# A change to a kernel

A Trainium2 kernel in raw Bass for eight cores. Each change is traced through the code before it is run; then its result is given, and at the end why.

## The inputs

From the reference program:

~~~python
D_MODEL = 2048
BATCH = 2
SEQ = 4096
DEPTH = 4
PLE_DIM = 256
ATTN_WIDTH = D_MODEL // 2
POOL_WIDTH = D_MODEL - ATTN_WIDTH
HEAD_DIM = 64
N_HEADS = ATTN_WIDTH // HEAD_DIM
N_KV_HEADS = max(1, N_HEADS // 8)
KV_GROUP = N_HEADS // N_KV_HEADS
WINDOW = 128
BLOCK = WINDOW
POOL_WINDOWS = (2, 4, 8, 16)
N_POOL_GROUPS = len(POOL_WINDOWS)
POOL_GROUP_DIM = POOL_WIDTH // N_POOL_GROUPS
REL_BUCKETS = 32
REL_MAX_DIST = 128
LN_EPS = 1e-5
DEEPNORM_ALPHA = (2.0 * DEPTH) ** 0.25
DEEPNORM_BETA = (8.0 * DEPTH) ** -0.25
Q_COLS = N_HEADS * HEAD_DIM
KV_COLS = N_KV_HEADS * HEAD_DIM
SPLIT_SIZES = (Q_COLS, KV_COLS, KV_COLS, ATTN_WIDTH, POOL_WIDTH, POOL_WIDTH)
SPLIT_POINTS = tuple(int(c) for c in np.cumsum(SPLIT_SIZES)[:-1])
IN_COLS = int(sum(SPLIT_SIZES))
def setup_inputs(seed: int = 0) -> dict:
    key = jax.random.key(seed)
    ks = jax.random.split(key, 14)
    f32 = jnp.float32
    x = jax.random.normal(ks[0], (BATCH, SEQ, D_MODEL), f32)
    p = jax.random.normal(ks[1], (DEPTH, BATCH, SEQ, PLE_DIM), f32)
    w_in = jax.random.normal(ks[2], (DEPTH, D_MODEL, IN_COLS), f32) * D_MODEL ** -0.5
    b_in = jax.random.normal(ks[3], (DEPTH, IN_COLS), f32) * 0.02
    w_out = jax.random.normal(ks[4], (DEPTH, D_MODEL, D_MODEL), f32) * (D_MODEL ** -0.5 * DEEPNORM_BETA)
    attn_sinks = jax.random.normal(ks[5], (DEPTH, N_HEADS), f32) * 0.5
    rel_bias = jax.random.normal(ks[6], (REL_BUCKETS, N_HEADS), f32) * 0.1
    w_pool = jax.random.normal(ks[7], (DEPTH, N_POOL_GROUPS, POOL_GROUP_DIM, POOL_GROUP_DIM), f32) * POOL_GROUP_DIM ** -0.5
    pool_scale = 1.0 + 0.1 * jax.random.normal(ks[8], (DEPTH, POOL_WIDTH), f32)
    w_ple = jax.random.normal(ks[9], (DEPTH, PLE_DIM, D_MODEL), f32) * PLE_DIM ** -0.5
    w_gate_ple = jax.random.normal(ks[10], (DEPTH, D_MODEL, D_MODEL), f32) * D_MODEL ** -0.5
    ln_gain = 1.0 + 0.02 * jax.random.normal(ks[11], (DEPTH, D_MODEL), f32)
    ln_bias = 0.02 * jax.random.normal(ks[12], (DEPTH, D_MODEL), f32)
    return {"x": x, "p": p, "w_in": w_in, "b_in": b_in, "w_out": w_out,
            "attn_sinks": attn_sinks, "rel_bias": rel_bias, "w_pool": w_pool,
            "pool_scale": pool_scale, "w_ple": w_ple, "w_gate_ple": w_gate_ple,
            "ln_gain": ln_gain, "ln_bias": ln_bias}
~~~

## The kernel

This version passes the check below. Parts that the changes do not touch are left out, as marked.

~~~python
import math
from contextlib import ExitStack
import numpy as np
import concourse.bass as bass
import concourse.mybir as mybir
from concourse.bass_utils import run_bass_kernel_spmd
F32 = mybir.dt.float32
BF16 = mybir.dt.bfloat16
U8 = mybir.dt.uint8
I32 = mybir.dt.int32
AF = mybir.ActivationFunctionType
ALU = mybir.AluOpType
AX = mybir.AxisListType
ESZ = {F32: 4, BF16: 2, U8: 1, I32: 4}
D = 2048
DC = 16
DEPTH = 4
B, S = 2, 4096
NCORES = 8
CHUNK = 1024
HALO = 512
T = CHUNK + HALO
NBLK = T // 128
KEEP = (NBLK - 1) * 128
ALPHA = (2.0 * DEPTH) ** 0.25
LN_EPS = 1e-5
SPLIT = 7
POOL_WINDOWS = (2, 4, 8, 16)
BIG = 1e30
NA = 34
CHUNK_AT = {"k": 0, "v": 1, "q": 2, "ga": 10, "u": 18, "gp": 26}
C_Q, C_K, C_GA, C_U, C_GP, C_PS, C_GAIN, C_BIAS, NCOL = 0, 8, 9, 17, 25, 33, 41, 57, 73
NSLOT = 5
ARENA_BYTES = 211456
class Arena:
    def __init__(self, tensor, size):
        self.t = tensor
        self.size = size
        self.top = 0
    def alloc(self, nbytes):
        off = (self.top + 31) // 32 * 32
        self.top = off + nbytes
        assert self.top <= self.size, ("SBUF arena overflow", self.top, self.size)
        return off
    def view(self, off, shape, dtype):
        n = int(np.prod(shape)) * ESZ[dtype]
        v = self.t[:, off:off + n].bitcast(dtype)
        if len(shape) == 1:
            return v
        names = "abcde"[:len(shape)]
        pat = "p (" + " ".join(names) + ") -> p " + " ".join(names)
        kw = {names[i]: shape[i] for i in range(len(shape) - 1)}
        return v.rearrange(pat, **kw)
    def new(self, shape, dtype):
        n = int(np.prod(shape)) * ESZ[dtype]
        off = self.alloc(n)
        return self.view(off, shape, dtype)
class Signal:
    def __init__(self, nc, stack, name, keys):
        self.sem = stack.enter_context(nc.semaphore(name))
        self.at = {k: i + 1 for i, k in enumerate(keys)}
        self.n = 0
    def __getitem__(self, key):
        return self.sem, self.at[key]
    def up(self, key):
        self.n += 1
        assert self.at[key] == self.n, key
        return self.sem, 1
class Landing:
    def __init__(self, nc, stack, name):
        self.sem = stack.enter_context(nc.semaphore(name))
        self.n = 0
    def up(self):
        self.n += 1
        return self.sem, 16
    def nth(self, n):
        return self.sem, 16 * n
class Slot:
    def __init__(self, kind, idx):
        self.kind, self.idx = kind, idx
        self.map = []
        self.score, self.turn, self.value = [], [], []
class Pass:
    def __init__(self, l, half):
        self.l, self.half = l, half
        self.b0, self.b1 = (l + 1, SPLIT) if half == "A" else (SPLIT, NBLK)
        self.nb = self.b1 - self.b0
        self.N = 128 * self.nb
        self.hal = 128 if half == "A" else 0
        self.wide = self.hal + self.N
        self.x0 = 128 * (self.b0 - 1)
        self.key0 = 0 if half == "A" else 1
# ... lines 93 to 120 left out
def pool_steps(p):
    return [2 + 2 * (pg + 2) + (2 if p.half == "A" else 0) - (0 if p.half == "A" else 1) for pg in range(4)]
def splits(n):
    return [(a, min(a + 512, n)) for a in range(0, n, 512)]
def build_program(n_layers):
    L = n_layers
    assert L == DEPTH
    nc = bass.Bass("TRN2", target_bir_lowering=False)
    def dram(name, shape, kind="ExternalInput"):
        return nc.dram_tensor(name, list(shape), F32, kind=kind).ap()
# ... lines 131 to 139 left out
    vbias_d = dram("vbias", [128, L * 128])
    bias_d = dram("bias", [128, 16 * 256])
    mask_d = dram("mask", [128, 256])
    flag_d = dram("flag", [128, 8])
# ... lines 144 to 146 left out
    stack = ExitStack()
    arena_t = stack.enter_context(nc.sbuf_tensor("arena", [128, ARENA_BYTES], U8))
    psum_t = stack.enter_context(nc.psum_tensor("psum", [128, 8, 512], F32))
    A = Arena(arena_t, ARENA_BYTES)
    x_off = A.alloc(DC * KEEP * 4)
    X = A.view(x_off, [DC, KEEP], F32)
    rxh = A.alloc(24576)
    rab = A.alloc(24576)
    ET = A.new([16, 256], BF16)
    KT = A.new([7 * 128], BF16)
    VT = A.new([7, 128], BF16)
    WS = A.new([NSLOT, 2048], BF16)
    Q_off = A.alloc(2 * 1280)
    SC = A.new([2, 2, 257], F32)
    PR = A.new([2, 2, 256], BF16)
    PTT = A.new([2, 2, 256], BF16)
    gt_off = A.alloc(5 * 2560)
    u_off = A.alloc(2624)
    t_off = A.alloc(2 * 1344)
    pt_off = A.alloc(2560)
    WE = A.new([2, 256], BF16)
    WP = A.new([512], BF16)
    COLS = A.new([L, NCOL], F32)
    HALF = A.new([L, 24], F32)
    SINK = A.new([L, 8, 2], F32)
    VB = A.new([L, 128], F32)
    FLAG = A.new([8], F32)
    NEGF = A.new([1], F32)
    INVC = A.new([4, 16], F32)
    IDF = A.new([128], F32)
    IDENT = A.new([128], BF16)
    ONEF = A.new([128], F32)
    ONE = A.new([2], BF16)
    NEGM = A.new([2, 2], F32)
    SUM = A.new([2, 2], F32)
    REC = A.new([2, 2], F32)
    UC = A.new([8, 16], F32)
    ST = A.new([16], F32)
    VAR, TMP, RS, MR = (A.new([8], F32) for _ in range(4))
    def ring(s):
        return psum_t[:, 2 * s:2 * s + 2, :].rearrange("p a b -> p (a b)")
    score_bank = psum_t[:, 4:6, :]
    spare_bank = psum_t[:, 4:6, :].rearrange("p a b -> p (a b)")
    turn_bank = psum_t[:, 6, 0:256].bitcast(BF16).rearrange("p (a b) -> p a b", a=2)
    stat_bank = psum_t[:, 6, :]
    value_bank = psum_t[:, 7, :]
    passes = [Pass(l, h) for l in range(L) for h in "AB"]
    first, final = passes[0], passes[-1]
    no = {p: i for i, p in enumerate(passes)}
    def prev(p):
        return passes[no[p] - 1] if no[p] else None
    def xh(p, dc, a, b):
        if p is first:
            return A.view(x_off, [DC, KEEP * 2], BF16)[:, dc, KEEP * 2 - p.wide + a:KEEP * 2 - p.wide + b]
        return A.view(rxh, [DC, p.wide], BF16)[:, dc, a:b]
    def ab(p, j):
        return A.view(rab, [DC, p.N], BF16)[:, j, :]
    def big_tile(p, k):
        if p is first:
            return A.view(gt_off + k * 3072 if k < 4 else rxh, [768], F32)
        return A.view(gt_off + k * 2560, [p.N], F32)
    def gate_a(p, j):
        return big_tile(p, j % 2)
    def th_tile(p):
        return big_tile(p, 2)
    def gate_p(p, jb):
        return big_tile(p, 3 + jb % 2)
    def q_tile(p, j):
        if p is first:
            return A.view(rxh + 3072 + (j % 2) * 1536, [768], BF16)
        return A.view(Q_off + (j % 2) * 1280, [p.N], BF16)
    def u_tile(p):
        return A.view(rxh + 6144 if p is first else u_off, [16 + p.N], F32)
    def t_tile(p, k):
        if p is first:
            return A.view(rxh + 9312 + k * 1600, [400], F32)
        return A.view(t_off + k * 1344, [336], F32)
    def p_tile(p):
        return A.view(rxh + 12544 if p is first else pt_off, [2, p.N], BF16)
    def y_tile(p, k, dch):
        return A.view(gt_off + (k * 3072 if p is first else k * 2560), [2, p.N], BF16)[:, dch % 2, :]
    def diag_tile(q, k):
        return A.view(gt_off + 5120 + k * q.N * 4, [q.N], F32)
    def r_tile(q):
        return A.view(rab + 20480, [q.N], F32)
    def mr_tile(q):
        return A.view(gt_off + 5120, [q.N], F32)
    def diff_tile(p, j):
        return ab(p, 8 + (j + 2 if j < 6 else j))
    def edge_table(p):
        return A.view(rxh + 20480 if p is first else rab + 23552, [2, 256], BF16)
    def xrow(p, d):
        return X[:, d, p.x0:p.x0 + p.N]
# ... lines 240 to 254 left out
    through_no = {k: n for n, k in enumerate(through)}
    def bank(key):
        return ring(through_no[key] % 2) if key in through_no else spare_bank
    def sig(name, keys):
        return Signal(nc, stack, name, list(keys))
# ... lines 260 to 268 left out
    def normed_at(d):
        return [] if d < 2 else [2 * d - 4, 2 * d - 3] if d < 4 else [d]
    chunk_mm = sig("chunk_mm", chunks)
    ple_mm = sig("ple_mm", rows)
    map_mm = sig("map_mm", [(p, jb) for p in passes for jb in range(8)])
    score_mm = sig("score_mm", of_subs)
    turn_mm = sig("turn_mm", of_subs)
    value_mm = sig("value_mm", of_subs)
    stat_mm = sig("stat_mm", rows)
    spread_mm = sig("spread_mm", [(p, k) for p in passes for k in ("r", "mr")])
    k_out = sig("k_out", passes)
    q_out = sig("q_out", [(p, j) for p in passes for j in range(8)])
    u_out = sig("u_out", u_order)
    th_out = sig("th_out", th_users)
    gate_in = sig("gate_in", [k for k in th_users if k[1] != "g"])
    prob_exp = sig("prob_exp", two_heads)
    turn_out = sig("turn_out", of_subs)
    y_hi = sig("y_hi", rows)
    y_sq = sig("y_sq", rows)
    spread_out = sig("spread_out", [(p, k) for p in passes for k in ("r", "mr")])
    ln_out = sig("ln_out", rows)
    init = sig("init", ["one", "onef", "ident", "half0", "half1", "half2", "sink", "negf"])
    table = sig("table", ["et"])
    v_out = sig("v_out", passes)
    carry = sig("carry", [(p, w) for p in passes if p.half == "A" for w in "kv"])
    ple_sum = sig("ple_sum", rows)
    th_done = sig("th_done", th_users)
    pool_step = sig("pool_step", [(p, j, k) for p, j in u_order for k in range(pool_steps(p)[j // 2])])
    b_out = sig("b_out", [(p, jb) for p in passes for jb in range(8)])
# ... lines 298 to 301 left out
    a_out = sig("a_out", of_subs)
# ... lines 303 to 309 left out
    xh_in = {(p, k): Landing(nc, stack, "in_xh%d_%d" % (no[p], k)) for p in passes[:2] for k in range(8)}
    x_in = {(p, k): Landing(nc, stack, "in_x%d_%d" % (no[p], k)) for p in passes[:2] for k in range(4)}
    w_in = [Landing(nc, stack, "in_w%d" % k) for k in range(NSLOT)]
    we_in = [Landing(nc, stack, "in_we%d" % k) for k in range(2)]
    wp_in = Landing(nc, stack, "in_wp")
    pt_in = Landing(nc, stack, "in_pt")
    out_done = Landing(nc, stack, "out")
    NCONST = 6
    def last_sub(p):
        return p, len(p.subs) - 1
    def sub_before(p, n, k=1):
        i = sub_no[p, n] - k
        return of_subs[i] if i >= 0 else None
    def pe_program(pe):
        def free_bank(key):
            n = through_no[key]
            if n < 2:
                return
            p, kind, idx = through[n - 2]
            if kind == "k":
                pe.wait_ge(*k_out[p])
            elif kind == "v":
                pe.wait_ge(*v_out[p])
            elif kind == "q":
                pe.wait_ge(*q_out[p, idx])
            elif kind == "u":
                pe.wait_ge(*u_out[p, idx])
# ... lines 337 to 342 left out
            elif kind == "map":
                pe.wait_ge(*b_out[p, idx])
            elif kind == "o":
                pe.wait_ge(*y_out[p, idx])
            else:
                pe.wait_ge(*spread_out[p, kind])
        def weights(key):
            n = chunk_no[key]
            pe.wait_ge(*w_in[n % NSLOT].nth(n // NSLOT + 1))
            return WS[:, n % NSLOT, :].rearrange("p (a b) -> p a b", a=DC)
        def wide_chunk(p, key, a, b):
            free_bank(key)
            W = weights(key)
            out = bank(key)
            if key[1] == "k" and no[p] >= 2:
                pe.wait_ge(*xh_out[p, DC - 1])
            for dc in range(DC):
                if key[1] == "k" and no[p] < 2 and dc % 2 == 0:
                    pe.wait_ge(*xh_in[p, dc // 2].nth(1))
                for c, d in splits(b - a):
                    mm = pe.matmul(out[:, c:d], lhsT=W[:, dc, :], rhs=xh(p, dc, a + c, a + d), start=(dc == 0), stop=(dc == DC - 1))
            mm.then_inc(*chunk_mm.up(key))
        def v_chunk(p):
            key = (p, "v", 0)
            free_bank(key)
            W = weights(key)
            out = bank(key)
            for i in range(p.wide // 128):
                for dc in range(DC):
                    mm = pe.matmul(out[:, i * 128:(i + 1) * 128], lhsT=xh(p, dc, i * 128, (i + 1) * 128), rhs=W[:, dc, :],
                                   start=(dc == 0), stop=(dc == DC - 1))
            mm.then_inc(*chunk_mm.up(key))
        def out_chunk(p, d):
            key = (p, "o", d)
            free_bank(key)
            W = weights(key)
            out = bank(key)
            order = [8, 9, 10, 11, 12, 13, 0, 1, 2, 3, 4, 5, 6, 14, 15, 7]
            for k, c in enumerate(order):
                if d == 0:
                    if k == 0:
                        pe.wait_ge(*b_out[p, 5])
                    if c == 14:
                        pe.wait_ge(*b_out[p, 7])
                    if c == 0:
                        pe.wait_ge(*a_out[p, 7 * p.nb - 1])
                    if c == 7:
                        for n in p.late:
                            values(p, n)
                        pe.wait_ge(*a_out[last_sub(p)])
                for a, b in splits(p.N):
                    mm = pe.matmul(out[:, a:b], lhsT=W[:, c, :], rhs=ab(p, c)[:, a:b], start=(k == 0), stop=(k == DC - 1))
            mm.then_inc(*chunk_mm.up(key))
        def ple(p, d):
            key = (p, "e", d)
            if d == 0:
                pe.wait_ge(*pt_in.nth(no[p] + 1))
            n = DC * no[p] + d
            pe.wait_ge(*we_in[n % 2].nth(n // 2 + 1))
            free_bank(key)
            W = WE[:, n % 2, :].rearrange("p (a b) -> p a b", a=2)
            for kc in range(2):
                for a, b in splits(p.N):
                    mm = pe.matmul(bank(key)[:, a:b], lhsT=W[:, kc, :], rhs=p_tile(p)[:, kc, a:b], start=(kc == 0), stop=(kc == 1))
            mm.then_inc(*ple_mm.up((p, d)))
        def pool_map(p, jb):
            pg = jb // 2
            W = WP.rearrange("p (a b) -> p a b", a=2)
            key = (p, "map", jb)
            pe.wait_ge(*wp_in.nth(4 * no[p] + pg + 1))
            pe.wait_ge(*pool_step[p, 2 * pg + 1, pool_steps(p)[pg] - 1])
            if key in through_no:
# ... lines 415 to 417 left out
            for kc in range(2):
                for a, b in splits(p.N):
                    mm = pe.matmul(bank(key)[:, a:b], lhsT=W[:, kc, (jb % 2) * 128:(jb % 2 + 1) * 128], rhs=diff_tile(p, 2 * pg + kc)[:, a:b],
                                   start=(kc == 0), stop=(kc == 1))
            mm.then_inc(*map_mm.up((p, jb)))
        def scores(p, n):
            j, i = p.subs[n]
            if n == 0:
                pe.wait_ge(*k_out[p])
                if p.half == "B":
                    pe.wait_ge(*carry[prev(p), "k"])
            pe.wait_ge(*q_out[p, j])
            if sub_before(p, n) is not None:
                pe.wait_ge(*score_in[sub_before(p, n) + (1,)])
            if n == 0 and no[p]:
                pe.wait_ge(*b_out[prev(p), 7])
            for hd in range(2):
                half = slice(64 * hd, 64 * hd + 64)
                mm = pe.matmul(score_bank[:, hd, 0:256], lhsT=q_tile(p, j)[half, i * 128:(i + 1) * 128],
                               rhs=KT[half, i * 128:(i + 2) * 128], start=True, stop=True)
            mm.then_inc(*score_mm.up((p, n)))
        def turns(p, n):
            P = PR[:, sub_no[p, n] % 2]
            pe.wait_ge(*prob_out[p, n, 1])
            if sub_before(p, n) is not None:
                pe.wait_ge(*turn_out[sub_before(p, n)])
            if n == 0 and no[p]:
                pe.wait_ge(*stat_step[prev(p), 0])
            for hd in range(2):
                for kc in range(2):
                    cols = slice(kc * 128, (kc + 1) * 128)
                    mm = pe.transpose(out=turn_bank[:, hd, cols], in_=P[:, hd, cols], identity=IDENT)
            mm.then_inc(*turn_mm.up((p, n)))
        def values(p, n):
            j, i = p.subs[n]
            PT = PTT[:, sub_no[p, n] % 2]
            if n == 0:
                pe.wait_ge(*v_out[p])
                if p.half == "B":
                    pe.wait_ge(*carry[prev(p), "v"])
            pe.wait_ge(*turn_out[p, n])
            if sub_before(p, n) is not None:
                pe.wait_ge(*a_out[sub_before(p, n)])
            for kc in range(2):
                for hd in range(2):
                    half = slice(64 * hd, 64 * hd + 64)
                    mm = pe.matmul(value_bank[half, 0:128], lhsT=VT[:, i + kc, half], rhs=PT[:, hd, kc * 128:(kc + 1) * 128],
                                   start=(kc == 0), stop=(kc == 1))
            mm.then_inc(*value_mm.up((p, n)))
        def stats(p, d):
            pe.wait_ge(*y_sq[p, d])
            if d == 0:
                pe.wait_ge(*turn_out[last_sub(p)])
            for k in range(2):
                for i in range(p.nb):
                    mm = pe.matmul(stat_bank[:, k * p.nb + i:k * p.nb + i + 1], lhsT=y_tile(p, k, d)[:, i * 128:(i + 1) * 128],
                                   rhs=ONE[:, 0:1], start=(d == 0 and k == 0 and i == 0), stop=(d == DC - 1), skip_group_check=True)
            mm.then_inc(*stat_mm.up((p, d)))
        def spread(q, k):
            key = (q, ("r", "mr")[k], 0)
            free_bank(key)
            pe.wait_ge(*stat_step[q, 14 + k])
            for a, b in splits(q.N):
                mm = pe.matmul(bank(key)[:, a:b], lhsT=ONEF, rhs=diag_tile(q, k)[:, a:b], start=True, stop=True)
            mm.then_inc(*spread_mm.up(key[:2]))
        pe.wait_ge(*init["ident"])
        for p in passes:
            q = prev(p)
# ... lines 486 to 515 left out
    def act_program(act):
        def col(p, k):
            return COLS[:, p.l, k:k + 1]
        def gate(p, kind, idx):
            key = (p, kind, idx)
            n = th_no[key]
            tile = gate_a(p, idx) if kind == "ga" else gate_p(p, idx)
            act.wait_ge(*chunk_mm[key])
            if idx > 1:
                act.wait_ge(*(a_out[p, (idx - 1) * p.nb - 1] if kind == "ga" else b_out[p, idx - 2]))
            act.activation(out=tile, in_=bank(key)[:, 0:p.N], func=AF.Identity,
                           bias=col(p, (C_GA if kind == "ga" else C_GP) + idx)).then_inc(*gate_in.up(key))
            if n:
                act.wait_ge(*th_done[th_users[n - 1]])
            act.wait_ge(*gate_in[key])
            act.activation(out=th_tile(p), in_=tile, func=AF.Tanh, scale=0.5).then_inc(*th_out.up(key))
        def tanh(p, d):
            key = (p, "g", d)
            act.wait_ge(*chunk_mm[key])
            act.wait_ge(*th_done[th_users[th_no[key] - 1]])
            act.activation(out=th_tile(p), in_=bank(key)[:, 0:p.N], func=AF.Tanh, scale=0.5).then_inc(*th_out.up(key))
        def spread(q, k):
            name = ("r", "mr")[k]
            act.wait_ge(*spread_mm[q, name])
            act.activation(out=r_tile(q) if k == 0 else mr_tile(q), in_=bank((q, name, 0))[:, 0:q.N],
                           func=AF.Copy).then_inc(*spread_out.up((q, name)))
        def ln_final(q, d):
            act.wait_ge(*ln_sub[q, d])
            act.activation(out=xrow(q, d), in_=xrow(q, d), func=AF.Identity, bias=col(q, C_BIAS + d),
                           scale=col(q, C_GAIN + d)).then_inc(*ln_out.up((q, d)))
        act.wait_ge(*const_in.nth(NCONST))
        act.wait_ge(*init["half2"])
        for p in passes:
            q = prev(p)
            for s in p.slots:
                key = (p, s.kind, s.idx)
                if s.kind == "k":
                    act.wait_ge(*chunk_mm[key])
                    if p.half == "B":
                        act.wait_ge(*carry[q, "k"])
                    elif q is not None:
                        act.wait_ge(*score_mm[last_sub(q)])
                    act.activation(out=KT[:, p.key0 * 128:p.key0 * 128 + p.wide], in_=bank(key)[:, 0:p.wide], func=AF.Identity,
                                   bias=col(p, C_K)).then_inc(*k_out.up(p))
                elif s.kind == "q":
                    act.wait_ge(*chunk_mm[key])
                    if s.idx > 1:
                        act.wait_ge(*score_mm[p, (s.idx - 1) * p.nb - 1])
                    act.activation(out=q_tile(p, s.idx), in_=bank(key)[:, 0:p.N], func=AF.Identity,
                                   bias=col(p, C_Q + s.idx)).then_inc(*q_out.up((p, s.idx)))
                elif s.kind == "u":
                    act.wait_ge(*chunk_mm[key])
# ... lines 568 to 570 left out
                    act.activation(out=u_tile(p)[:, h:], in_=bank(key)[:, 0:16 - h + p.N], func=AF.Identity,
                                   bias=col(p, C_U + s.idx)).then_inc(*u_out.up((p, s.idx)))
                elif s.kind == "g":
                    tanh(p, s.idx)
                elif s.kind in ("ga", "gp"):
                    gate(p, s.kind, s.idx)
                for n in s.turn:
                    act.wait_ge(*turn_mm[p, n])
                    if sub_before(p, n, 2) is not None:
                        act.wait_ge(*value_mm[sub_before(p, n, 2)])
                    act.activation(out=PTT[:, sub_no[p, n] % 2], in_=turn_bank, func=AF.Copy).then_inc(*turn_out.up((p, n)))
                for n in s.score:
                    k = sub_no[p, n] % 2
                    act.wait_ge(*score_in[p, n, 1])
                    for hd in range(2):
                        act.activation(out=SC[:, k, hd, :], in_=SC[:, k, hd, :], func=AF.Exp, bias=NEGM[:, k, hd:hd + 1], scale=-1.0,
                                       accum_out=SUM[:, k, hd:hd + 1]).then_inc(*prob_exp.up((p, n, hd)))
            for d in range(DC):
                if q is not None:
# ... lines 590 to 592 left out
                if d > 1:
                    act.wait_ge(*stat_mm[p, d - 2])
                act.activation(out=y_tile(p, 0, d), in_=xrow(p, d), func=AF.Copy).then_inc(*y_hi.up((p, d)))
                act.activation(out=y_tile(p, 1, d), in_=xrow(p, d), func=AF.Square).then_inc(*y_sq.up((p, d)))
                if d < 2 and q is not None:
                    spread(q, d)
# ... lines 599 to 602 left out
    def dve_program(dve):
        def gate(p, kind, idx):
            key = (p, kind, idx)
            tile = gate_a(p, idx) if kind == "ga" else gate_p(p, idx)
            dve.wait_ge(*th_out[key])
            dve.scalar_tensor_tensor(out=tile, in0=th_tile(p), scalar=1.0, in1=tile, op0=ALU.add, op1=ALU.mult).then_inc(*th_done.up(key))
        def residual(p, d):
            th = th_tile(p)
# ... lines 611 to 614 left out
            if no[p] < 2 and d % 4 == 0:
                dve.wait_ge(*x_in[p, d // 4].nth(1))
            if no[p] >= 2:
                dve.wait_ge(*ln_out[passes[no[p] - 2], d])
# ... lines 619 to 621 left out
        def pool_mix(p, jb):
            key = (p, "map", jb)
            dve.wait_ge(*th_done[p, "gp", jb])
            dve.wait_ge(*map_mm[p, max(jb, 7) if jb >= 6 else jb])
            dve.scalar_tensor_tensor(out=ab(p, 8 + jb), in0=bank(key)[:, 0:p.N], scalar=HALF[:, p.l, 16 + jb:17 + jb],
                                     in1=gate_p(p, jb), op0=ALU.mult, op1=ALU.mult).then_inc(*b_out.up((p, jb)))
        def pooling(p, j, h):
            pg = j // 2
# ... lines 630 to 632 left out
            H = p.N // 2
            def up():
                pooled.append(len(pooled))
                return pool_step.up((p, j, pooled[-1]))
            def done():
                return pool_step[p, j, pooled[-1]]
# ... lines 639 to 650 left out
            for k in range(pg + 1):
                n = H + w - 2 ** (k + 1)
                off = 2 ** k
                dst = t_tile(p, k % 2)
                dve.tensor_tensor(out=dst[:, 0:n], in0=src[:, off:off + n], in1=src[:, 0:n], op=ALU.add).then_inc(*up())
                dve.wait_ge(*done())
                src = dst
# ... lines 658 to 666 left out
        def score_sum(p, n):
# ... lines 668 to 670 left out
            if (p, n) in edges:
                table_ = edge_table(p)
                dve.wait_ge(*score_in[sub_before(p, n) + (1,)])
                dve.tensor_scalar(out=table_[:, :, 0:128], in0=pair[:, :, 0:128], scalar1=NEGF[:, 0:1], scalar2=None,
                                  op0=ALU.add).then_inc(*edge_in.up((p, n, 0)))
                dve.tensor_copy(out=table_[:, :, 128:256], in_=pair[:, :, 128:256]).then_inc(*edge_in.up((p, n, 1)))
                dve.wait_ge(*edge_in[p, n, 1])
                pair = table_
            if sub_before(p, n, 2) is not None:
                dve.wait_ge(*prob_out[sub_before(p, n, 2) + (1,)])
            dve.tensor_copy(out=SC[:, k, :, 256], in_=SINK[:, p.l, j, :]).then_inc(*score_in.up((p, n, "sink")))
            dve.wait_ge(*score_mm[p, n])
            for hd in range(2):
                dve.tensor_tensor_reduce(out=SC[:, k, hd, 0:256], in0=score_bank[:, hd, 0:256], in1=pair[:, hd, :], scale=-0.125,
                                         scalar=SINK[:, p.l, j, hd:hd + 1], op0=ALU.add, op1=ALU.min,
                                         accum_out=NEGM[:, k, hd:hd + 1]).then_inc(*score_in.up((p, n, hd)))
        def score_norm(p, n):
            k = sub_no[p, n] % 2
            dve.wait_ge(*prob_exp[p, n, 1])
            dve.reciprocal(out=REC[:, k, :], in_=SUM[:, k, :]).then_inc(*prob_rec.up((p, n)))
            dve.wait_ge(*prob_rec[p, n])
            if sub_before(p, n, 2) is not None:
                dve.wait_ge(*turn_mm[sub_before(p, n, 2)])
            for hd in range(2):
                dve.tensor_scalar(out=PR[:, k, hd, :], in0=SC[:, k, hd, 0:256], scalar1=REC[:, k, hd:hd + 1], scalar2=None,
                                  op0=ALU.mult).then_inc(*prob_out.up((p, n, hd)))
        def attended(p, n):
            j, i = p.subs[n]
            cols = slice(i * 128, (i + 1) * 128)
            dve.wait_ge(*value_mm[p, n])
            dve.wait_ge(*th_done[p, "ga", j])
            dve.scalar_tensor_tensor(out=ab(p, j)[:, cols], in0=value_bank[:, 0:128], scalar=0.5, in1=gate_a(p, j)[:, cols],
                                     op0=ALU.mult, op1=ALU.mult).then_inc(*a_out.up((p, n)))
        def statistics(q):
            nb = q.nb
            def up(k):
                return stat_step.up((q, k))
            def need(k):
                dve.wait_ge(*stat_step[q, k])
            mean, var, r, tmp, mr = ST[:, 0:nb], VAR[:, 0:nb], RS[:, 0:nb], TMP[:, 0:nb], MR[:, 0:nb]
            dve.wait_ge(*stat_mm[q, DC - 1])
            dve.tensor_scalar(out=ST[:, 0:2 * nb], in0=stat_bank[:, 0:2 * nb], scalar1=1.0 / D, scalar2=None, op0=ALU.mult).then_inc(*up(0))
            need(0)
            dve.tensor_tensor(out=tmp, in0=mean, in1=mean, op=ALU.mult).then_inc(*up(1))
            need(1)
            dve.scalar_tensor_tensor(out=var, in0=ST[:, nb:2 * nb], scalar=4.0 * LN_EPS, in1=tmp, op0=ALU.add, op1=ALU.subtract).then_inc(*up(2))
            need(2)
            dve.tensor_scalar(out=r.bitcast(I32), in0=var.bitcast(I32), scalar1=-0.5, scalar2=float(0x5f3759df), op0=ALU.mult,
                              op1=ALU.add).then_inc(*up(3))
            for k in range(3):
                need(3 + 3 * k)
# ... lines 722 to 724 left out
                need(5 + 3 * k)
                dve.scalar_tensor_tensor(out=r, in0=tmp, scalar=1.5, in1=r, op0=ALU.add, op1=ALU.mult).then_inc(*up(6 + 3 * k))
            need(12)
            dve.tensor_tensor(out=mr, in0=mean, in1=r, op=ALU.mult).then_inc(*up(13))
        def diagonals(q):
            nb = q.nb
            dve.wait_ge(*stat_step[q, 13])
            for k, v in enumerate((RS[:, 0:nb], MR[:, 0:nb])):
                dve.tensor_tensor(out=diag_tile(q, k).rearrange("p (a b) -> p a b", b=128), in0=IDF.unsqueeze(1).broadcast_to([128, nb, 128]),
                                  in1=v.unsqueeze(2).broadcast_to([128, nb, 128]), op=ALU.mult).then_inc(*stat_step.up((q, 14 + k)))
        def normalise(q, ds):
            for d in ds:
                dve.wait_ge(*spread_out[q, "r"])
                dve.tensor_tensor(out=xrow(q, d), in0=xrow(q, d), in1=r_tile(q), op=ALU.mult).then_inc(*ln_mul.up((q, d)))
            for d in ds:
                dve.wait_ge(*spread_out[q, "mr"])
                dve.wait_ge(*ln_mul[q, d])
                dve.tensor_tensor(out=xrow(q, d), in0=xrow(q, d), in1=mr_tile(q), op=ALU.subtract).then_inc(*ln_sub.up((q, d)))
        dve.memset(ONE, 1.0).then_inc(*init.up("one"))
        dve.memset(ONEF, 1.0).then_inc(*init.up("onef"))
        dve.wait_ge(*const_in.nth(NCONST))
        dve.tensor_copy(out=IDENT, in_=IDF).then_inc(*init.up("ident"))
        for k, c in enumerate((C_GA, C_GP, C_PS)):
            dve.tensor_scalar(out=HALF[:, :, 8 * k:8 * k + 8], in0=COLS[:, :, c:c + 8], scalar1=0.5, scalar2=None,
                              op0=ALU.mult).then_inc(*init.up("half%d" % k))
        dve.tensor_scalar(out=SINK, in0=SINK, scalar1=-1.0, scalar2=None, op0=ALU.mult).then_inc(*init.up("sink"))
        dve.tensor_scalar(out=NEGF, in0=FLAG[:, 0:1], scalar1=-1.0, scalar2=BIG, op0=ALU.add, op1=ALU.mult).then_inc(*init.up("negf"))
        dve.wait_ge(*init["negf"])
        pooled = []
        for p in passes:
            q = prev(p)
            scored, half_done = [], None
            for s in p.slots:
                for n in scored:
# ... lines 759 to 762 left out
                if s.kind == "v":
                    if q is not None:
                        statistics(q)
                    dve.wait_ge(*chunk_mm[p, "v", 0])
                    if q is not None:
                        dve.wait_ge(*value_mm[last_sub(q)])
                    nv = p.wide // 128
                    dve.tensor_tensor(out=VT[:, p.key0:p.key0 + nv, :], in0=bank((p, "v", 0))[:, 0:p.wide].rearrange("p (a b) -> p a b", a=nv),
                                      in1=VB[:, p.l, :].unsqueeze(1).broadcast_to([128, nv, 128]), op=ALU.add).then_inc(*v_out.up(p))
                elif s.kind == "ga":
                    gate(p, "ga", s.idx)
                elif s.kind == "gp":
                    gate(p, "gp", s.idx)
                elif s.kind == "g":
                    residual(p, s.idx)
                if p is first and s.kind == "q" and s.idx == 0:
                    dve.wait_ge(*table_in.nth(2))
                    dve.scalar_tensor_tensor(out=ET, in0=ET, scalar=8.0, in1=PR[:, 0, 0, :].unsqueeze(1).broadcast_to([128, 16, 256]), op0=ALU.mult,
                                             op1=ALU.add).then_inc(*table.up("et"))
                    dve.wait_ge(*table["et"])
                for jb in s.map:
# ... lines 784 to 794 left out
            if q is not None:
                dve.wait_ge(*b_out[p, 7])
                dve.wait_ge(*th_done[p, "g", DC - 1])
                diagonals(q)
            if p.half == "A":
                dve.wait_ge(*score_mm[last_sub(p)])
                dve.tensor_copy(out=KT[:, 0:128], in_=KT[:, p.N:p.N + 128]).then_inc(*carry.up((p, "k")))
                dve.wait_ge(*value_mm[last_sub(p)])
                dve.tensor_copy(out=VT[:, 0, :], in_=VT[:, p.nb, :]).then_inc(*carry.up((p, "v")))
            nx = passes[no[p] + 1] if 1 <= no[p] < len(passes) - 1 else None
            def next_copy(k):
                a = nx.x0 - nx.hal
                dve.wait_ge(*ln_out[q, k])
                dve.tensor_copy(out=xh(nx, k, 0, nx.wide), in_=X[:, k, a:a + nx.wide]).then_inc(*xh_out.up((nx, k)))
            for d in range(DC):
                if q is not None:
# ... lines 811 to 818 left out
                dve.scalar_tensor_tensor(out=xrow(p, d), in0=bank((p, "o", d))[:, 0:p.N], scalar=2.0, in1=xrow(p, d), op0=ALU.mult,
                                         op1=ALU.add).then_inc(*y_out.up((p, d)))
        statistics(final)
        diagonals(final)
        for d in range(0, DC, 2):
            normalise(final, [d, d + 1])
    def pool_program(pool):
        def load(key):
            p, kind, idx = key
            n = chunk_no[key]
            if n >= NSLOT:
                pool.wait_ge(*chunk_mm[chunks[n - NSLOT]])
            src = wG_d[p.l, idx] if kind == "g" else wO_d[p.l, idx] if kind == "o" else wA_d[p.l, CHUNK_AT[kind] + idx]
            pool.dma_start(out=WS[:, n % NSLOT, :], in_=src).then_inc(*w_in[n % NSLOT].up())
        def x_copy(p, k):
            for_two = xT_d[2 * k:2 * k + 2, :, (p.b0 * 128 - p.hal):p.b1 * 128].rearrange("a p t -> p a t")
            if p is first:
                dst = A.view(x_off, [DC, KEEP * 2], BF16)[:, 2 * k:2 * k + 2, KEEP * 2 - p.wide:]
            else:
                dst = A.view(rxh, [DC, p.wide], BF16)[:, 2 * k:2 * k + 2, :]
            pool.dma_start(out=dst, in_=for_two).then_inc(*xh_in[p, k].up())
        for p in passes:
            for s in p.slots:
# ... lines 842 to 851 left out
                if s.kind == "gp" and s.idx % 2 == 1:
                    n = 4 * no[p] + s.idx // 2
                    if n:
                        pool.wait_ge(*map_mm[passes[(n - 1) // 4], 2 * ((n - 1) % 4) + 1])
                    pool.dma_start(out=WP, in_=wP_d[p.l, s.idx // 2]).then_inc(*wp_in.up())
                load(key)
# ... lines 858 to 863 left out
            for d in range(DC):
                load((p, "o", d))
                if p is first and d == 4:
                    pool.wait_ge(*ple_mm[p, DC - 1])
                    pool.wait_ge(*b_out[p, 7])
                    pool.wait_ge(*score_mm[last_sub(p)])
                if p is first and 4 <= d < 12:
                    x_copy(passes[1], d - 4)
    def sp_program(sp):
        for dst, src in ((COLS.rearrange("p a b -> p (a b)"), cols_d), (SINK.rearrange("p a b c -> p (a b c)"), sink_d),
                         (VB.rearrange("p a b -> p (a b)"), vbias_d), (FLAG, flag_d),
                         (INVC.rearrange("p a b -> p (a b)"), invc_d), (IDF, ident_d)):
            sp.dma_start(out=dst, in_=src).then_inc(*const_in.up())
        for p in passes[:2]:
            for k in range(4):
                if k:
                    sp.wait_ge(*chunk_mm[p, "g", 4 * k - 4])
                elif p is first:
                    sp.wait_ge(*chunk_mm[p, "k", 0])
                else:
                    sp.wait_ge(*chunk_mm[first, "g", DC - 1])
                sp.dma_start(out=X[:, 4 * k:4 * k + 4, p.x0:p.x0 + p.N],
                             in_=xT_d[4 * k:4 * k + 4, :, p.b0 * 128:p.b1 * 128].rearrange("a p t -> p a t")).then_inc(*x_in[p, k].up())
        for p in passes[-2:]:
            for d in range(DC):
                sp.wait_ge(*ln_out[p, d])
                sp.dma_start(out=out_d[d][:, p.b0 * 128 - HALO:p.b1 * 128 - HALO], in_=xrow(p, d)).then_inc(*out_done.up())
        sp.wait_ge(*out_done.nth(2 * DC))
    block = stack.enter_context(nc.Block())
    block.tensor(pe_program)
# ... lines 894 to 900 left out
def _t5_bucket(dist):
    max_exact = 16
    d = np.maximum(dist, 0)
    d_f = np.maximum(d, 1).astype(np.float64)
    large = max_exact + (np.log(d_f / max_exact) / math.log(128 / max_exact) * (32 - max_exact)).astype(np.int64)
    large = np.minimum(large, 31)
    return np.where(d < max_exact, d, large)
# ... lines 908 to 920 left out
def _pair_cols(j):
    return np.concatenate([64 * j + np.arange(64), 512 + 64 * j + np.arange(64)])
# ... lines 923 to 925 left out
    def chunk(cols):
        w = w_in[:, cols]
        return w.reshape(DC, 128, 128).transpose(1, 0, 2).reshape(128, 2048)
# ... lines 929 to 934 left out
    for kind, lists in where.items():
# ... lines 936 to 949 left out
    def ochunks(w, kc):
        r = w.reshape(kc, 128, DC, 128).transpose(2, 1, 0, 3)
        return np.ascontiguousarray(r).reshape(DC, 128, kc * 128)
# ... lines 953 to 957 left out
    sink = np.stack([sk[0:8], sk[8:16]], axis=1).reshape(16)
    return wA, wP, wG, wO, wE, cols, sink, b_in[1152:1280]
_PROG_CACHE = {}
def _get_prog(n_layers):
    if n_layers not in _PROG_CACHE:
        _PROG_CACHE[n_layers] = build_program(n_layers)
    return _PROG_CACHE[n_layers]
def _run_layers(x_full, inp, layers):
# ... lines 966 to 970 left out
    bias = np.ascontiguousarray(gathered[:, :, heads].transpose(0, 2, 1)).reshape(128, 16 * 256)
# ... lines 972 to 978 left out
    sink = np.tile(np.concatenate([w[6] for w in lw])[None], (128, 1)).astype(np.float32)
    vbias = np.tile(np.concatenate([w[7] for w in lw])[None], (128, 1)).astype(np.float32)
    p_all = np.asarray(inp["p"], np.float32)
    in_maps = []
    for c in range(NCORES):
# ... lines 984 to 994 left out
        first = ch == 0
        in_maps.append({
# ... lines 997 to 1000 left out
            "invc": np.tile((inv_head if first else inv_std).reshape(1, 64), (128, 1)).astype(np.float32),
# ... lines 1002 to 1010 left out
def kernel(**inputs):
    x = np.asarray(inputs["x"], np.float32)
    return _run_layers(x, inputs, list(range(DEPTH)))
~~~

## The check

Each version is built for the chip and then run in the instruction-level simulator with its race detector on. The run must end, and the outputs must be finite and agree with the reference within bounds. A version can fail by a data race, a semaphore race, a deadlock, NaN or inf, wrong values, a read of memory that it has not written, or a refusal by the build. The simulator fills memory that was never written with NaN and refuses most reads of bytes that still belong to an earlier tile.

## Change 1, to the kernel above

~~~diff
--- before.py
+++ after.py
@@ -153,14 +153,14 @@
     rxh = A.alloc(24576)
     rab = A.alloc(24576)
     ET = A.new([16, 256], BF16)
-    KT = A.new([7 * 128], BF16)
-    VT = A.new([7, 128], BF16)
+    KT = A.new([2, 7 * 128], BF16)
+    VT = A.new([7, 2, 128], BF16)
     WS = A.new([NSLOT, 2048], BF16)
     Q_off = A.alloc(2 * 1280)
     SC = A.new([2, 2, 257], F32)
     PR = A.new([2, 2, 256], BF16)
     PTT = A.new([2, 2, 256], BF16)
-    gt_off = A.alloc(5 * 2560)
+    gt_off = A.alloc(4 * 2560)
     u_off = A.alloc(2624)
     t_off = A.alloc(2 * 1344)
     pt_off = A.alloc(2560)
@@ -169,7 +169,7 @@
     COLS = A.new([L, NCOL], F32)
     HALF = A.new([L, 24], F32)
     SINK = A.new([L, 8, 2], F32)
-    VB = A.new([L, 128], F32)
+    VB = A.new([2, 128], F32)
     FLAG = A.new([8], F32)
     NEGF = A.new([1], F32)
     INVC = A.new([4, 16], F32)
@@ -185,7 +185,7 @@
     VAR, TMP, RS, MR = (A.new([8], F32) for _ in range(4))
     def ring(s):
         return psum_t[:, 2 * s:2 * s + 2, :].rearrange("p a b -> p (a b)")
-    score_bank = psum_t[:, 4:6, :]
+    score_bank = psum_t[:, 4, :]
     spare_bank = psum_t[:, 4:6, :].rearrange("p a b -> p (a b)")
     turn_bank = psum_t[:, 6, 0:256].bitcast(BF16).rearrange("p (a b) -> p a b", a=2)
     stat_bank = psum_t[:, 6, :]
@@ -203,14 +203,14 @@
         return A.view(rab, [DC, p.N], BF16)[:, j, :]
     def big_tile(p, k):
         if p is first:
-            return A.view(gt_off + k * 3072 if k < 4 else rxh, [768], F32)
+            return A.view(gt_off + k * 3072 if k < 3 else rxh, [768], F32)
         return A.view(gt_off + k * 2560, [p.N], F32)
     def gate_a(p, j):
         return big_tile(p, j % 2)
     def th_tile(p):
         return big_tile(p, 2)
     def gate_p(p, jb):
-        return big_tile(p, 3 + jb % 2)
+        return big_tile(p, 3 if jb < 7 else 0)
     def q_tile(p, j):
         if p is first:
             return A.view(rxh + 3072 + (j % 2) * 1536, [768], BF16)
@@ -226,7 +226,9 @@
     def y_tile(p, k, dch):
         return A.view(gt_off + (k * 3072 if p is first else k * 2560), [2, p.N], BF16)[:, dch % 2, :]
     def diag_tile(q, k):
-        return A.view(gt_off + 5120 + k * q.N * 4, [q.N], F32)
+        if k and q is first:
+            return A.view(rxh + 20480, [q.N], F32)
+        return A.view(gt_off + 5120 + k * 2560, [q.N], F32)
     def r_tile(q):
         return A.view(rab + 20480, [q.N], F32)
     def mr_tile(q):
@@ -276,7 +278,7 @@
     value_mm = sig("value_mm", of_subs)
     stat_mm = sig("stat_mm", rows)
     spread_mm = sig("spread_mm", [(p, k) for p in passes for k in ("r", "mr")])
-    k_out = sig("k_out", passes)
+    k_out = sig("k_out", [(p, hd) for p in passes for hd in range(2)])
     q_out = sig("q_out", [(p, j) for p in passes for j in range(8)])
     u_out = sig("u_out", u_order)
     th_out = sig("th_out", th_users)
@@ -287,7 +289,7 @@
     y_sq = sig("y_sq", rows)
     spread_out = sig("spread_out", [(p, k) for p in passes for k in ("r", "mr")])
     ln_out = sig("ln_out", rows)
-    init = sig("init", ["one", "onef", "ident", "half0", "half1", "half2", "sink", "negf"])
+    init = sig("init", ["one", "onef", "ident", "half0", "half1", "half2", "sink", "negf", "zerok", "zero"])
     table = sig("table", ["et"])
     v_out = sig("v_out", passes)
     carry = sig("carry", [(p, w) for p in passes if p.half == "A" for w in "kv"])
@@ -313,6 +315,7 @@
     we_in = [Landing(nc, stack, "in_we%d" % k) for k in range(2)]
     wp_in = Landing(nc, stack, "in_wp")
     pt_in = Landing(nc, stack, "in_pt")
+    vb_in = Landing(nc, stack, "in_vb")
     out_done = Landing(nc, stack, "out")
     NCONST = 6
     def last_sub(p):
@@ -327,7 +330,7 @@
                 return
             p, kind, idx = through[n - 2]
             if kind == "k":
-                pe.wait_ge(*k_out[p])
+                pe.wait_ge(*k_out[p, 1])
             elif kind == "v":
                 pe.wait_ge(*v_out[p])
             elif kind == "q":
@@ -423,7 +426,7 @@
         def scores(p, n):
             j, i = p.subs[n]
             if n == 0:
-                pe.wait_ge(*k_out[p])
+                pe.wait_ge(*k_out[p, 1])
                 if p.half == "B":
                     pe.wait_ge(*carry[prev(p), "k"])
             pe.wait_ge(*q_out[p, j])
@@ -431,11 +434,8 @@
                 pe.wait_ge(*score_in[sub_before(p, n) + (1,)])
             if n == 0 and no[p]:
                 pe.wait_ge(*b_out[prev(p), 7])
-            for hd in range(2):
-                half = slice(64 * hd, 64 * hd + 64)
-                mm = pe.matmul(score_bank[:, hd, 0:256], lhsT=q_tile(p, j)[half, i * 128:(i + 1) * 128],
-                               rhs=KT[half, i * 128:(i + 2) * 128], start=True, stop=True)
-            mm.then_inc(*score_mm.up((p, n)))
+            pe.matmul(score_bank, lhsT=q_tile(p, j)[:, i * 128:(i + 1) * 128], rhs=KT[:, :, i * 128:(i + 2) * 128], start=True,
+                      stop=True).then_inc(*score_mm.up((p, n)))
         def turns(p, n):
             P = PR[:, sub_no[p, n] % 2]
             pe.wait_ge(*prob_out[p, n, 1])
@@ -460,9 +460,8 @@
                 pe.wait_ge(*a_out[sub_before(p, n)])
             for kc in range(2):
                 for hd in range(2):
-                    half = slice(64 * hd, 64 * hd + 64)
-                    mm = pe.matmul(value_bank[half, 0:128], lhsT=VT[:, i + kc, half], rhs=PT[:, hd, kc * 128:(kc + 1) * 128],
-                                   start=(kc == 0), stop=(kc == 1))
+                    mm = pe.matmul(value_bank[:, 0:128], lhsT=VT[:, i + kc, hd, :], rhs=PT[:, hd, kc * 128:(kc + 1) * 128],
+                                   start=(kc == 0 and hd == 0), stop=(kc == 1 and hd == 1))
             mm.then_inc(*value_mm.up((p, n)))
         def stats(p, d):
             pe.wait_ge(*y_sq[p, d])
@@ -521,8 +520,12 @@
             n = th_no[key]
             tile = gate_a(p, idx) if kind == "ga" else gate_p(p, idx)
             act.wait_ge(*chunk_mm[key])
-            if idx > 1:
-                act.wait_ge(*(a_out[p, (idx - 1) * p.nb - 1] if kind == "ga" else b_out[p, idx - 2]))
+            if kind == "ga" and idx > 1:
+                act.wait_ge(*a_out[p, (idx - 1) * p.nb - 1])
+            if kind == "gp" and 0 < idx < 7:
+                act.wait_ge(*b_out[p, idx - 1])
+            if kind == "gp" and idx == 7:
+                act.wait_ge(*a_out[p, 7 * p.nb - 1])
             act.activation(out=tile, in_=bank(key)[:, 0:p.N], func=AF.Identity,
                            bias=col(p, (C_GA if kind == "ga" else C_GP) + idx)).then_inc(*gate_in.up(key))
             if n:
@@ -555,8 +558,12 @@
                         act.wait_ge(*carry[q, "k"])
                     elif q is not None:
                         act.wait_ge(*score_mm[last_sub(q)])
-                    act.activation(out=KT[:, p.key0 * 128:p.key0 * 128 + p.wide], in_=bank(key)[:, 0:p.wide], func=AF.Identity,
-                                   bias=col(p, C_K)).then_inc(*k_out.up(p))
+                    elif no[p] == 0:
+                        act.wait_ge(*init["zero"])
+                    for hd in range(2):
+                        half = slice(64 * hd, 64 * hd + 64)
+                        act.activation(out=KT[half, hd, p.key0 * 128:p.key0 * 128 + p.wide], in_=bank(key)[half, 0:p.wide], func=AF.Identity,
+                                       bias=COLS[half, p.l, C_K:C_K + 1]).then_inc(*k_out.up((p, hd)))
                 elif s.kind == "q":
                     act.wait_ge(*chunk_mm[key])
                     if s.idx > 1:
@@ -681,7 +688,7 @@
             dve.tensor_copy(out=SC[:, k, :, 256], in_=SINK[:, p.l, j, :]).then_inc(*score_in.up((p, n, "sink")))
             dve.wait_ge(*score_mm[p, n])
             for hd in range(2):
-                dve.tensor_tensor_reduce(out=SC[:, k, hd, 0:256], in0=score_bank[:, hd, 0:256], in1=pair[:, hd, :], scale=-0.125,
+                dve.tensor_tensor_reduce(out=SC[:, k, hd, 0:256], in0=score_bank[:, hd * 256:hd * 256 + 256], in1=pair[:, hd, :], scale=-0.125,
                                          scalar=SINK[:, p.l, j, hd:hd + 1], op0=ALU.add, op1=ALU.min,
                                          accum_out=NEGM[:, k, hd:hd + 1]).then_inc(*score_in.up((p, n, hd)))
         def score_norm(p, n):
@@ -749,7 +756,9 @@
                               op0=ALU.mult).then_inc(*init.up("half%d" % k))
         dve.tensor_scalar(out=SINK, in0=SINK, scalar1=-1.0, scalar2=None, op0=ALU.mult).then_inc(*init.up("sink"))
         dve.tensor_scalar(out=NEGF, in0=FLAG[:, 0:1], scalar1=-1.0, scalar2=BIG, op0=ALU.add, op1=ALU.mult).then_inc(*init.up("negf"))
-        dve.wait_ge(*init["negf"])
+        dve.memset(KT.rearrange("p a b -> p (a b)"), 0.0).then_inc(*init.up("zerok"))
+        dve.memset(VT.rearrange("p a b c -> p (a b c)"), 0.0).then_inc(*init.up("zero"))
+        dve.wait_ge(*init["zero"])
         pooled = []
         for p in passes:
             q = prev(p)
@@ -767,8 +776,12 @@
                     if q is not None:
                         dve.wait_ge(*value_mm[last_sub(q)])
                     nv = p.wide // 128
-                    dve.tensor_tensor(out=VT[:, p.key0:p.key0 + nv, :], in0=bank((p, "v", 0))[:, 0:p.wide].rearrange("p (a b) -> p a b", a=nv),
-                                      in1=VB[:, p.l, :].unsqueeze(1).broadcast_to([128, nv, 128]), op=ALU.add).then_inc(*v_out.up(p))
+                    if p.l >= 2 and p.half == "A":
+                        dve.wait_ge(*vb_in.nth(p.l - 1))
+                    halves = VT.rearrange("p n a (b c) -> p n (a b) c", b=2)[:, p.key0:p.key0 + nv, 0:4:3, :]
+                    dve.tensor_tensor(out=halves, in0=bank((p, "v", 0))[:, 0:p.wide].rearrange("p (n a c) -> p n a c", n=nv, a=2),
+                                      in1=VB[:, p.l % 2, :].rearrange("p (a c) -> p a c", a=2).unsqueeze(1).broadcast_to([128, nv, 2, 64]),
+                                      op=ALU.add).then_inc(*v_out.up(p))
                 elif s.kind == "ga":
                     gate(p, "ga", s.idx)
                 elif s.kind == "gp":
@@ -798,9 +811,9 @@
                 diagonals(q)
             if p.half == "A":
                 dve.wait_ge(*score_mm[last_sub(p)])
-                dve.tensor_copy(out=KT[:, 0:128], in_=KT[:, p.N:p.N + 128]).then_inc(*carry.up((p, "k")))
+                dve.tensor_copy(out=KT[:, :, 0:128], in_=KT[:, :, p.N:p.N + 128]).then_inc(*carry.up((p, "k")))
                 dve.wait_ge(*value_mm[last_sub(p)])
-                dve.tensor_copy(out=VT[:, 0, :], in_=VT[:, p.nb, :]).then_inc(*carry.up((p, "v")))
+                dve.tensor_copy(out=VT[:, 0, :, :], in_=VT[:, p.nb, :, :]).then_inc(*carry.up((p, "v")))
             nx = passes[no[p] + 1] if 1 <= no[p] < len(passes) - 1 else None
             def next_copy(k):
                 a = nx.x0 - nx.hal
@@ -871,7 +884,7 @@
                     x_copy(passes[1], d - 4)
     def sp_program(sp):
         for dst, src in ((COLS.rearrange("p a b -> p (a b)"), cols_d), (SINK.rearrange("p a b c -> p (a b c)"), sink_d),
-                         (VB.rearrange("p a b -> p (a b)"), vbias_d), (FLAG, flag_d),
+                         (VB.rearrange("p a b -> p (a b)"), vbias_d[:, 0:256]), (FLAG, flag_d),
                          (INVC.rearrange("p a b -> p (a b)"), invc_d), (IDF, ident_d)):
             sp.dma_start(out=dst, in_=src).then_inc(*const_in.up())
         for p in passes[:2]:
@@ -884,6 +897,9 @@
                     sp.wait_ge(*chunk_mm[first, "g", DC - 1])
                 sp.dma_start(out=X[:, 4 * k:4 * k + 4, p.x0:p.x0 + p.N],
                              in_=xT_d[4 * k:4 * k + 4, :, p.b0 * 128:p.b1 * 128].rearrange("a p t -> p a t")).then_inc(*x_in[p, k].up())
+        for l in range(2, L):
+            sp.wait_ge(*v_out[passes[2 * l - 3]])
+            sp.dma_start(out=VB[:, l % 2, :], in_=vbias_d[:, l * 128:(l + 1) * 128]).then_inc(*vb_in.up())
         for p in passes[-2:]:
             for d in range(DC):
                 sp.wait_ge(*ln_out[p, d])
~~~

### Trace

1. Hunks in order.
- Arena: KT becomes [2, 896], VT [7, 2, 128], gt four tiles instead of five, VB two rows instead of L.
- score_bank becomes PSUM bank 4 alone.
- big_tile: the first pass puts k = 3 in rxh. gate_p uses tile 3 for jb < 7 and tile 0 for jb 7.
- diag_tile: the second diagonal moves, to rxh+20480 for the first pass.
- k_out has two keys per pass; init gains zerok and zero; a new Landing vb_in appears.
- PE: one scores matmul; values accumulates four matmuls in one region.
- ACT: gp waits change; KT is written in two halves.
- DVE: zeroing memsets, strided VT write, wider carry copies, a vb_in wait.
- SP: const load of two VB rows, then two later VB loads.

2. Space: KT grows 1792 to 3584 bytes, VT 1792 to 3584, gt shrinks by 2560, VB shrinks 2048 to 1024. The sum is 1792 + 1792 - 2560 - 1024 = 0, so the arena top is unchanged apart from 32-byte rounding, and every changed size is a multiple of 32. No overflow.

3. Do the tiles fit gt's 10240 bytes? First pass: k = 0..2 end at 9216, and k = 3 goes to rxh 0..3072, below q_tile at rxh+3072. Other passes have N at most 640, so four tiles of 2560 end at exactly 10240. diag 0 of the first pass takes 5120..8192; other passes use 5120..7680 and 7680..10240. All fit.

4. Is rxh+20480..23552 free for the first pass's second diagonal? It is written during pass 1, whose xh is 16·640·2 = 20480 bytes, ending where the diagonal begins. The first pass's edge_table there was used by DVE a pass earlier. Pass 2's xh is 16·768·2 = 24576 bytes and reaches it from row 13 on. next_copy(13) carries `dve.wait_ge(*ln_out[q, k])`; that depends on ln_sub, which needs spread_out "mr", which needs the PE's read of the diagonal. Ordered.

5. Does x_copy overwrite the first pass's gate_p in rxh? The Pool program waits `b_out[p, 7]` before it, and that is DVE's last gate_p read. Closed.

6. Scores: lhsT is all 128 partitions of q, rhs is KT [128, 2, 256], 512 columns, one bank. KT[half, hd] holds the head's rows and the opposite half must be zero. The memset zeroes all of KT, and pass 0's ACT path reaches `elif no[p] == 0` with q None, so it waits init["zero"]. ACT then writes only its own half, and the carry copies both halves, zeros included. Head hd lands in columns hd·256..hd·256+255, which is what tensor_tensor_reduce reads. The waits use `k_out[p, 1]`, the second of two increments. Values are right.

7. Values: "(a b)" gives indices 0..3 and `0:4:3` takes 0 and 3, so head 0 fills columns 0..63 of a = 0 and head 1 columns 64..127 of a = 1. The rest stays zero from init. The four matmuls write all 128 output partitions, with start only at kc = 0, hd = 0, so adding the zero halves is harmless and the bits are cleared once. The previous reader is held by a_out of the preceding sub. The DVE write has three free dimensions (nv, 2, 64), within the three-dimensional pattern that the Trainium skill gives for tensor_tensor. Closed.

8. Can the gp waits deadlock? gp idx, 0 < idx < 7, now waits `b_out[idx-1]`, where the old line waited idx-2. On DVE, gate(gp, idx) precedes `for jb in s.map` within a slot, so if map idx-1 sat in gp idx's own slot or later, ACT and DVE would block each other. The slot lists are left out, so this cannot be decided. Tile 0 for jb 7 is consistent with pool_mix(6), which needs map_mm 7. gp 7 waits `a_out[p, 7*p.nb - 1]`, the last read of ga 6's tile 0; whether those subs precede the gp 7 slot is likewise in unseen lines. Open, not a finding.

9. Is tile 0 safe after jb 7? y_tile 0 shares it. Out chunk 0 waits `b_out[p, 7]` before c = 14; ACT's wait ahead of y is left out. The shape of the dependency suggests order through y_out.

10. VB contents: const loads layers 0 and 1 into rows 0 and 1. For l = 2 SP waits `v_out[passes[1]]`, the last read of layer 0's row; for l = 3, `v_out[passes[3]]`, the last of layer 1's. So no write overtakes a reader. DVE waits vb_in.nth(1), that is 16, at pass 4 and nth(2), 32, at pass 6; half B follows on the same engine.

11. Are the increments that meet 16 unique? SP issues the l = 2 load after v_out of pass 1. It then waits only v_out of pass 3 and issues the l = 3 load on the same semaphore. What lies between? v_out of pass 3 is DVE work with p.l = 1, so `if p.l >= 2` is false and nobody has waited vb_in by then. DVE first waits vb_in ≥ 16 at pass 4, which follows v_out of pass 3. At that point both loads may be in flight: no wait shows the first has landed before the second is issued.

12. Does the shared SP queue order them? The Trainium skill's DMA page says completion is not FIFO per issuing engine, and that two DMAs in flight sharing one semaphore let a wait for 16·(k+1) pass on the later DMA's early increments; one semaphore per in-flight slot is its remedy. So the threshold 16 can be met by part of l = 3's count while l = 2's bytes are missing. In time the first load has about two passes to land, so values would normally be right; the ordering is nevertheless not established.

13. Do the older Landings share this shape? const_in and out_done show full-count waits. x_in and xh_in have one semaphore per load. w_in's reuse waits on chunk_mm, and wp_in's on map_mm; those matmuls themselves waited for the earlier landing. vb_in lacks any such link between its loads.

14. Weighing: space, block-diagonal algebra, zeroing and tile reuse hold on the printed lines. The gp waits rest on unseen slot lists. The vb_in wait at pass 4 is a visible fault on every schedule in the sense of missing order. The forecast is a semaphore race on vb_in, with a deadlock around the gp waits as the lesser possibility.

Verdict before the run: it fails with a semaphore race (chance of passing: 25 in 100).

### Result

The version failed with a semaphore race.

~~~text
SemaphoreRace: DVE (I-32060) waits for semaphore $172 in_vb >= 16, which can be met by SP (I-37486) (incremented it to 16) and also by SP (I-37488) (incremented it to 32): on hardware the wait may pass after either.
~~~

## Trying a fix

Steps 11 and 12 found it: DVE's `in_vb >= 16` counts I-37486, while I-37488 brings 32 ordered after neither that wait nor the first landing. The repair can order the loads; an SP wait between them does so without another semaphore.

~~~diff
--- before.py
+++ after.py
@@ -900,4 +900,6 @@
         for l in range(2, L):
             sp.wait_ge(*v_out[passes[2 * l - 3]])
+            if l > 2:
+                sp.wait_ge(*vb_in.nth(l - 2))
             sp.dma_start(out=VB[:, l % 2, :], in_=vbias_d[:, l * 128:(l + 1) * 128]).then_inc(*vb_in.up())
         for p in passes[-2:]:
~~~

Before the layer 3 load SP waits for 16, so its increments come after all those that DVE's first wait counts; the second wait counts all 32. SP waits only on a load already issued, so no cycle arises, and no bytes or semaphores are added. The printed outputs of the other SP loads stay as they were. A hidden fault in the gp waits or in left-out lines remains the main risk, though the message shows both loads reached. Chance of passing: 86 in 100.

The patched version passed the check.

The run confirms that the added SP wait closes the race on `in_vb` and that no other fault shows in the simulator; the patched version was not run on a chip. The patch cures the fault: the layer 3 load starts only once the layer 2 row has landed. It gives up the overlap of the two loads and keeps all of the change. A semaphore of its own for each of the two loads would remove the race as well.

## Why change 1 failed

A wait for a count is safe when each increment it does not count comes after that wait or after the counted ones. The Trainium skill's DMA page says why: a later DMA's early engine completions can fill the count, so DVE could add a stale bias row. All of pass 2 between the loads makes that unlikely. Before the change, `const_in` covered the whole VB, waited for in full.

The trace in hindsight. The forecast before the run was right. Steps 11 and 12 decided it, and they hold. One detail of step 8 is false, without effect on the forecast: for gp 1 the old line, under `if idx > 1`, had no such wait, so `b_out[p, 0]` is a new wait there. Recounted: the arena sum 1792 + 1792 - 2560 - 1024 is 0; pass 2's xh is 24576 bytes; `const_in` has six loads for NCONST = 6.

Steps 8 and 9 rested on left-out slot lists and ACT lines and were kept open; step 9's "suggests order through y_out" is a guess. The patched version keeps the gp waits and the tile 0 reuse, so the simulator found neither a deadlock nor a race there. Step 7's three-dimensional operand also stands in it.

To carry over. When a table loaded once becomes slots refilled by several DMAs, check each wait that counts some of the loads on a semaphore and not the others: a load that it does not count must be issued after that wait or after the counted landings, or have its own semaphore. Releasing the readers of a slot's old contents does not by itself order its refill after a load into another slot.
